# A change to a kernel

A Trainium2 kernel in raw Bass. Each change is traced through the code before it is run; then its result is given, and at the end why.

## The inputs

From the reference program:

~~~python
D_MODEL = 1024
BATCH = 1
SEQ = 256
DEPTH = 1
DEC_BATCH = 8
DEC_SEQ = 1
PAST_LEN = 2048
PAGE_SIZE = 128
N_BRANCH = 4
BR_WIDTH = D_MODEL // 2
N_GROUPS = 4
GROUP_CH = BR_WIDTH // N_GROUPS
CHUNK = 128
CONV_B_WIDTH = 3
POOL_WINDOWS = (2, 4, 8, 16)
POOL_STATE = max(POOL_WINDOWS) - 1
CONF_WIDTH = 31
N_EXPERTS = 64
TOP_K = 8
N_EXPERT_GROUPS = 8
TOPK_GROUPS = 4
D_EXPERT = D_MODEL // 4
D_SHARED = D_EXPERT
ROUTED_SCALE = 2.5
EPS = 1e-6
A_COLS = 2 * BR_WIDTH
B_COLS = 3 * BR_WIDTH
C_COLS = BR_WIDTH
D_COLS = 2 * BR_WIDTH
G_COLS = N_BRANCH * D_MODEL
IN_COLS = A_COLS + B_COLS + C_COLS + D_COLS + G_COLS
IN_SPLITS = (A_COLS, A_COLS + B_COLS, A_COLS + B_COLS + C_COLS, A_COLS + B_COLS + C_COLS + D_COLS)
kernel_name = "hybrid_gated_conv_pool_chunkmlp_moe_decoder_step"
~~~

The reference program's inputs, by name, type and shape:

~~~text
x_prompt: float32 [1, 256, 1024]
x_sample: float32 [8, 1, 1024]
state_conv: float32 [1, 8, 2, 512]
state_pool: float32 [1, 8, 15, 512]
state_conf: float32 [1, 8, 30, 512]
c_prompt: float32 [1, 1024]
c_sample: float32 [8, 1024]
ada_w: float32 [1, 1024, 6144]
ada_b: float32 [1, 6144]
norm1_g: float32 [1, 1024]
norm2_g: float32 [1, 1024]
w_in: float32 [1, 1024, 8192]
sgu_ln_g: float32 [1, 512]
sgu_ln_b: float32 [1, 512]
sgu_w: float32 [1, 4, 128, 128]
sgu_b: float32 [1, 4, 128]
conv_w: float32 [1, 3, 512]
pool_w: float32 [1, 4, 128, 128]
pool_scale: float32 [1, 512]
conf_w: float32 [1, 31, 512]
conf_b: float32 [1, 512]
conf_ln_g: float32 [1, 512]
conf_ln_b: float32 [1, 512]
w_branch: float32 [1, 4, 512, 1024]
w_out: float32 [1, 1024, 1024]
router_w: float32 [1, 1024, 64]
router_bias: float32 [1, 64]
e_gate: float32 [1, 64, 1024, 256]
e_up: float32 [1, 64, 1024, 256]
e_down: float32 [1, 64, 256, 1024]
s_gate: float32 [1, 1024, 256]
s_up: float32 [1, 1024, 256]
s_down: float32 [1, 256, 1024]
final_g: float32 [1024]
~~~

## The kernel

This version passes the check below. Parts that the changes do not touch are left out, as marked.

~~~python
from contextlib import ExitStack
import numpy as np
import concourse.bass as bass
from concourse import mybir
F32 = mybir.dt.float32
F32R = mybir.dt.float32r
I32 = mybir.dt.int32
BF16 = mybir.dt.bfloat16
ALU = mybir.AluOpType
ACT = mybir.ActivationFunctionType
AX = mybir.AxisListType
P = 128
D = 1024
KT = D // P
BR = D // 2
CT = BR // P
SEQ = 256
NS = 8
TOK = SEQ + NS
TILES = [(0, P), (P, P), (2 * P, NS)]
NC_ROWS = NS + 1
HC, HP, HF = 2, 15, 30
NE = 64
NG = 8
TOPG = 4
FE = D // 4
EPS = 1e-6
ROUTED_SCALE = 2.5
BLK = 512
UNIT = BLK // 2
ADA_TILE = 32
ADA_COLS = BLK // 4
# ... lines 33 to 41 left out
SPLIT_AT = {u: i for i, u in enumerate(SPLIT)}
FIRST_UNIT = SPLIT[0]
K_HALVES = SPLIT[0:2]
FIRST_BRANCH = SPLIT_AT["win", 8 + 2 * BR_ORDER[0], 0]
PER_BRANCH = 6
AHEAD = 4
# ... lines 48 to 54 stand in the diff
def jobs_of_mixer():
    out = ["cT", ("ada_first", 0)] + [("hT", m) for m in range(KT // 2)] + ["hT_samples", "prow0", ("modT", 0)]
    for kind, j in BLOCKS:
# ... lines 58 to 66 left out
        elif kind == "win":
# ... lines 68 to 73 left out
        elif kind == "br":
# ... lines 75 to 99 left out
CAP = P
ROUNDS = -(-TOK // CAP)
UNROLL = 4
NPARAM = 8
HALF = CAP // 2
QUARTER = CAP // 4
# ... lines 106 to 110 left out
ROWS_OF_JOB = (CAP, QUARTER, HALF, QUARTER)
ROWS_OF_LIGHT_JOB = (QUARTER, HALF, QUARTER, HALF)
ROWS_OF_FIRST_JOB = (CAP, CAP, QUARTER, HALF)
# ... lines 114 to 116 left out
LAST = NE // UNROLL - 1
LOOP_FROM = LIGHT_FIRST + 2
LAST_FULL = LIGHT_FIRST + FULL_GROUPS
LOOP_TO = LAST - 2
SHARED_IN = {1: (0,), 2: (1,)}
SUM_BANKS = (5, 6, 0, 5, 6, 0, 5, 0)
SHEETS = 2 * LAST + 3
# ... lines 124 to 129 stand in the diff
def bass_decoder_step(nc, x_prompt, x_sample, state_conv, state_pool, state_conf, c_prompt, c_sample,
                      ada_w, ada_b, norm1_g, norm2_g, w_in, sgu_ln_g, sgu_ln_b, sgu_w, sgu_b,
                      conv_w, pool_w, pool_scale, conf_w, conf_b, conf_ln_g, conf_ln_b,
                      w_branch, w_out, router_w, router_bias, e_gate, e_up, e_down,
                      s_gate, s_up, s_down, final_g,
                      y_prompt, y_sample, conv_p, pool_p, conf_p, conv_s, pool_s, conf_s, chunk_v_s,
                      h_table, y_even, y_odd):
    with ExitStack() as ctx:
# ... lines 138 to 149 left out
        psum = ctx.enter_context(nc.psum_tensor("psum", [P, NBANK, 512], F32))
# ... lines 151 to 172 left out
        x_sb = sb("x_sb", [P, 3, D])
        xn = sb_twin("xn", [P, 3, D])
        hT = sb_twin("hT", [P, KT, TOK])
        mod_room = sb_twin("mod_room", [P, 4 * D])
        mod = mod_room[0:NC_ROWS, :]
        bc = sb_twin("bc", [P, 4, D])
# ... lines 179 to 202 left out
        ident = sb("ident", [P, P])
# ... lines 204 to 209 left out
        st = sb("st", [P, 3, 8])
# ... lines 211 to 227 left out
        epsc = sb("epsc", [P, 1])
# ... lines 229 to 235 left out
        zeros = sb("zeros", [P, P])
# ... lines 237 to 249 left out
        y_rows = mT[:, :, :].rearrange("p k t -> p (k t)")[:, 0:2 * D].rearrange("p (b d) -> p b d", b=2)
# ... lines 251 to 262 left out
        accT = in_mid(KT * TOK).rearrange("p (c t) -> p c t", c=KT)
# ... lines 264 to 268 left out
        xnf = xn[:, :, :].rearrange("p t d -> p (t d)")
# ... lines 270 to 277 left out
        m_samples = poolH.rearrange("p c s h -> p (c s h)")[:, 0:KT * (SAMPLE_TILE + NS)].rearrange("p (k m) -> p k m", k=KT)
# ... lines 279 to 282 left out
        to_token = hTf[:, 1536:1536 + 2 * TOK].rearrange("p (a t) -> p a t", a=2)
# ... lines 284 to 286 left out
        rest = slot_gate[:, :, 0, :]
        sh_silu = mTf[:, 0:2 * TOK].rearrange("p (j t) -> p j t", j=2)
# ... lines 289 to 295 stand in the diff
        bank_free = [sem(f"bank_free{b}") for b in range(NBANK)]
        ring_full = [sem(f"ring_full{s}") for s in range(RING)]
        ada_full = [sem(f"ada_full{s}") for s in range(KT)]
        names = """cnt_ready ld_c ya_ready v_stored row_out rows_spread sh_load ld_mod2 consts tables_zero x2_sq
                   sh_down_load h2_stored up_done down_done x_xt x_w tokens_in to_token_ready bank3_copied bank4_gated sum_full sum_taken token_taken acc_gated last_sum x_fin x_gated x_added
# ... lines 301 to 307 stand in the diff
                   v_std y_hi_ready dn_ready yd_ready mrg_ready m_hi_ready
                   silu_ready x_silu fin_red fin_sq dve_chain slab_used first_half_used first_mod_ready sg_used  xgt_act xgt_dve actT_ready sort_in sort_rank job_ready ld_prow x_shift""".split()
        S = {n: sem(n) for n in names}
# ... lines 311 to 324 left out
        def rows_of(i, t, n, a, b):
            return mod[0:n, i * D + a:i * D + b] if t == 2 else bc[0:n, i, a:b]
# ... lines 327 to 329 left out
        def unit_source(kind, j, h):
            if kind == "br":
                return w_branch[0, j, :, h * BLK:(h + 1) * BLK].rearrange("(k p) n -> p k n", p=P)
# ... lines 333 to 366 left out
        def rows_used(i, j):
            if isinstance(i, int) and i == 0:
                return ROWS_OF_FIRST_JOB[j]
            if last_group(i):
                return QUARTER
            return (ROWS_OF_LIGHT_JOB if light_group(i) else ROWS_OF_JOB)[j]
# ... lines 373 to 392 left out
        def rows_at(i, j):
            at = place_of(i, j)[1]
            return slice(at, at + rows_used(i, j))
# ... lines 396 to 399 left out
        def next_sheet(i, j):
            if j == UNROLL - 1:
                return None if isinstance(i, int) and i == LAST else (i + 1, 0)
# ... lines 403 to 419 left out
        def slots_of(i, j):
            return max(rows_used(i, j), HALF)
        gate_v = e_gate[0].rearrange("e (p k) f -> e p (k f)", k=KT)
# ... lines 423 to 428 stand in the diff
        def extra_passes(eng, longest, step, prepare=None, finish=None):
            with eng.If(longest > CAP):
# ... lines 431 to 439 left out
        def _(sp):
            sp.dma_start(crow[0:NS], c_sample).then_inc(S["ld_c"], 16)
            sp.dma_start(crow[NS:NC_ROWS], c_prompt).then_inc(S["ld_c"], 16)
            def load(dst, src, name):
                sp.dma_start(dst, src).then_inc(S[name], 16)
            def load_ada(j):
                src = ada_w[0, :, j * BLK:(j + 1) * BLK].rearrange("(k p) n -> p k n", p=P)
# ... lines 447 to 496 left out
            for t0, p, a in ((0, P, 2), (SEQ, NS, 1)):
                sp.dma_start(y_odd[t0:t0 + p * a].rearrange("(p a) (b c) -> p (a b) c", p=p, c=P),
                             zeros[0:p, :].unsqueeze(1).to_broadcast([p, a * KT, P])).then_inc(S["tables_zero"], 16)
# ... lines 500 to 544 left out
            def extra(r, job, n):
                sp.wait_ge(S["x_xt"], n + 1)
                e = sp.value_load(order_i[0:1, bass.ds(job, 1)], min_val=0, max_val=NE - 1)
                for at, view in ((0, gate_v), (2048, up_v), (4096, down_v)):
# ... lines 549 to 564 stand in the diff
            def link(ins):
                n_chain[0] += 1
                ins.then_inc(S["pool_chain"], 1)
                pool.wait_ge(S["pool_chain"], n_chain[0])
            g = nc.gpsimd
            link(g.memset(ident[:], 0.0))
            g.affine_select(out=ident[:], in_=ident[:], compare_op=ALU.not_equal, fill=1.0, base=0,
                            pattern=[[-1, P]], channel_multiplier=1).then_inc(S["consts"], 1)
            g.memset(xn[:, 2, :], 0.0)
            g.memset(zeros[:], 0.0)
# ... lines 575 to 619 left out
            def spread(i):
# ... lines 621 to 623 left out
                if i == 2:
                    pool.wait_ge(S["g2_rows"], 1)
                if i in (1, 3):
                    pool.wait_ge(S["st_stored"], 6 * 16)
                g.dma_start(h_table[i:i + 1], mod[NS:NC_ROWS, i * D:(i + 1) * D]).then_inc(S["row_out"], 16)
                pool.wait_ge(S["row_out"], 16 * (i + 1))
                need(pool, S["rows_spread"], 16 * i)
                g.dma_start(bc[:, i, :], h_table[i:i + 1, :].to_broadcast([P, D])).then_inc(S["rows_spread"], 16)
# ... lines 632 to 634 left out
            for m, t in enumerate(MIX_ORDER):
                t0, n = TILES[t]
                pool.wait_ge(S["h2_ready"], m + 1)
                g.dma_start(h_table[t0:t0 + n], xn[0:n, t, :]).then_inc(S["h2_stored"], 16)
# ... lines 639 to 658 left out
            g.dma_start(fing, final_g.rearrange("(a d) -> a d", a=1).to_broadcast([P, D])).then_inc(S["ld_fin"], 16)
# ... lines 660 to 662 left out
            for i in range(LOOP_FROM):
                body(i)
            with pool.Fori(LOOP_FROM, LOOP_TO) as i:
# ... lines 666 to 671 stand in the diff
                g.indirect_dma_start(out=xg[0], out_offset=None, in_=h_table,
                                     in_offset=bass.IndirectOffsetOnAxis(ap=idx[:, 0, 0:1].bitcast(mybir.dt.uint32), axis=0),
                                     bounds_check=last_token, oob_is_err=False).then_inc(S["x_gat"], 16)
                pool.wait_ge(S["x_y"], n + 1)
                pool.sem_inc(S["dma_may_go"], 1)
                g.indirect_dma_start(out=y_odd, out_offset=bass.IndirectOffsetOnAxis(ap=idx[:, 0, 0:1].bitcast(mybir.dt.uint32), axis=0),
                                     in_=y_rows[:, 0, :], in_offset=None,
# ... lines 679 to 685 left out
        def _(pe):
            mm = nc.tensor.matmul
# ... lines 688 to 750 left out
            pe.wait_ge(S["x_norm"], 3)
# ... lines 752 to 765 left out
            def first_columns(half, cs, ks):
# ... lines 767 to 771 left out
                for k in ks:
                    pe.wait_ge(S["h_split"], CT * half + k + 1)
# ... lines 774 to 828 left out
            pe.wait_ge(S["v_ready"], 1)
            pe.wait_ge(S["ws_ready"], 1)
# ... lines 831 to 836 left out
            pe.wait_ge(S["ld_param"], NPARAM * 16)
            pe.wait_ge(S["pooled_ready"], CT)
# ... lines 839 to 841 left out
            for n, k in enumerate(BR_ORDER):
                if n == 3:
                    pe.wait_ge(S["dconv_ready"], 1)
# ... lines 845 to 849 left out
                if n == 3:
                    pe.wait_ge(S["sq_ready"], 1)
# ... lines 852 to 869 left out
            def turn_h(t):
                t0, n = TILES[t]
# ... lines 872 to 877 left out
            def mix(t, j, h, ks):
                t0, n = TILES[t]
# ... lines 880 to 908 left out
            def logits(out, t, ks):
                t0, n = TILES[t]
# ... lines 911 to 1042 left out
            def down(i, j):
# ... lines 1044 to 1048 left out
                if in_last:
                    pe.wait_ge(S["ys_act"], 2 * UNROLL * LAST + j)
                    pe.wait_ge(S["ys_dve"], 2 * UNROLL * LAST + j)
                else:
                    need(pe, S["ys_dve"], 2 * e - 1)
                if rows_used(i, j) == QUARTER:
                    for f in range(2):
                        for q in range(4):
                            if f == 0 and q == 2 and not in_last:
                                need(pe, S["ys_dve"], 2 * e)
                            last = mm(psum[q * QUARTER:(q + 1) * QUARTER, 3 + q // 2, 0:FE], a[:, f, 0:QUARTER], w[:, f, q * FE:(q + 1) * FE],
                                      start=(f == 0), stop=(f == 1), tile_position=(0, q * QUARTER))
                            if f and q % 2:
                                last.then_inc(S["down_done"], 1)
                elif rows_used(i, j) == CAP:
                    for h in range(2):
                        if h and not in_last:
                            need(pe, S["ys_dve"], 2 * e)
                        for f in range(2):
                            last = mm(psum[:, 3 + h, :], a[:, f, :], w[:, f, h * BLK:(h + 1) * BLK], start=(f == 0), stop=(f == 1))
                        last.then_inc(S["down_done"], 1)
                else:
                    if not in_last:
                        need(pe, S["ys_dve"], 2 * e)
                    for f in range(2):
                        left = mm(psum[HALF:CAP, 3, :], a[:, f, 0:HALF], w[:, f, 0:BLK], start=(f == 0), stop=(f == 1), tile_position=(0, HALF))
                        if f:
                            left.then_inc(S["down_done"], 1)
                        right = mm(psum[0:HALF, 4, :], a[:, f, 0:HALF], w[:, f, BLK:], start=(f == 0), stop=(f == 1), tile_position=(0, 0))
# ... lines 1078 to 1087 stand in the diff
                elif isinstance(i, int) and i == 1:
                    sheets, jobs, tokens = ((0, 0),), UNROLL, 3
                else:
                    sheets, jobs, tokens = ((1, 0), (0, 1)), UNROLL * i, in_tokens(i - 1, 1)
                pe.wait_ge(S["to_token_ready"], tokens)
                pe.wait_ge(S["ys_dve"], 2 * jobs)
# ... lines 1094 to 1097 left out
                for c in range(KT):
# ... lines 1099 to 1101 left out
                    for f in shared_in(i):
                        mm(out, sh_dn[:, f, c * P:(c + 1) * P], sh_actT[:, f, :], start=(f == shared_in(i)[0]), stop=False)
                    for b, a in sheets:
                        for y in y_sheets[b]:
                            last = mm(out, as_r(y[:, c * P:(c + 1) * P]), as_r(to_token[:, a, :]),
                                      start=((b, a) == sheets[0] and y is y_sheets[b][0] and not shared_in(i)),
                                      stop=((b, a) == sheets[-1] and y is y_sheets[b][1]))
                    last.then_inc(S["sum_full"], 1)
            def turn_sums(t, h):
                pe.wait_ge(S["acc_gated"], h + 1)
                for c in range(4):
                    mm(psum[:, LAST_BANKS[t][h], c * P:(c + 1) * P], accT[:, 4 * h + c, t * P:(t + 1) * P], ident[:, :],
                       start=(c == 0), stop=False)
# ... lines 1115 to 1124 stand in the diff
                turn_act(LAST, UNROLL - 1)
                turn_sums(1, 0)
                down(LAST, UNROLL - 1)
# ... lines 1128 to 1142 stand in the diff
                    pi, pj = (i if j else i - 1), (j - 1) % UNROLL
                    if not prev:
                        up(i, j, range(4))
# ... lines 1146 to 1177 left out
            body(LAST, last=True)
            last_sums()
            def extra(r, e, n):
                pe.wait_ge(S["x_oh"], n + 1)
                for t in range(3):
                    rhs = tab_job[:, t, :, :].rearrange("p e c -> p (e c)")[:, bass.ds(LISTC * e, LISTC)]
                    last = mm(psum[:, LIST_BANK, 0:LISTC], oh_job[:, 0, t, :], rhs, start=(t == 0), stop=(t == 2))
# ... lines 1185 to 1191 left out
                for k in range(KT):
                    last = mm(psum[:, 0, :], xgT[0][:, k, :], w_gu[0][:, k], start=(k == 0), stop=(k == KT - 1))
                last.then_inc(S["x_gu"], 1)
                pe.wait_ge(S["x_act"], n + 1)
                for h in range(2):
                    last = turn(psum[:, 2, h * P:(h + 1) * P], act[:, 0, h:FE:2], P)
                last.then_inc(S["x_tact"], 1)
                pe.wait_ge(S["x_actT"], n + 1)
                for h in range(2):
                    for f in range(2):
# ... lines 1202 to 1207 stand in the diff
            def link(ins):
                n_chain[0] += 1
                ins.then_inc(S["act_chain"], 1)
                ac.wait_ge(S["act_chain"], n_chain[0])
            def load(dst, src, name):
                ac.dma_start(dst, src).then_inc(S[name], 16)
            F = nc.scalar.activation
            load(x_sb[:, 0:2, :], x_prompt[0].rearrange("(t p) d -> p t d", p=P), "ld_x")
            load(x_sb[0:NS, 2, :], x_sample[:, 0, :], "ld_x")
# ... lines 1217 to 1223 left out
            F(crow[:, :], crow[:, :], ACT.Silu).then_inc(S["c_silu"], 1)
            def row_norm(src_sem, value, done):
                ac.wait_ge(src_sem, value)
                for t, (t0, n) in enumerate(TILES):
                    last = F(xn[0:n, t, :], x_sb[0:n, t, :], ACT.Square, accum_out=st[0:n, t, 0:1])
                link(last)
                F(st[:, :, 1], st[:, :, 0], ACT.Sqrt, scale=1.0 / D, bias=epsc[:, 0:1]).then_inc(done, 1)
# ... lines 1231 to 1233 left out
            def split_until(end):
                for m in range(n_split[0], min(end, 2 * len(SPLIT))):
# ... lines 1236 to 1238 left out
                    if u == ("out", 0, 0):
                        ac.wait_ge(S["dconv_ready"], 1)
# ... lines 1241 to 1248 left out
                    F(as_r(high(u, q)), low(u, q), ACT.Copy).then_inc(S["w_hi"], 1)
# ... lines 1250 to 1252 left out
            def h_high(k):
                ac.wait_ge(S["h_prompt"], k + 1)
                ac.wait_ge(S["h_ready"], k + 1)
                F(as_r(hT_hi[:, k, :]), hT[:, k, :], ACT.Copy).then_inc(S["h_hi"], 1)
# ... lines 1257 to 1263 left out
            for half in range(2):
                split_until(2 * half + 1)
                ac.wait_ge(S["g1_ready"], half + 1)
                for k in range(4 * half, 4 * half + 4):
                    await_freed(ac, ("hT", k // 2))
                    F(hT[:, k, 0:SEQ], hT[:, k, 0:SEQ], ACT.Identity, scale=G1[:, k, NS:NC_ROWS], bias=S1[:, k, NS:NC_ROWS]).then_inc(S["h_prompt"], 1)
# ... lines 1270 to 1284 left out
            def state_rows(name, rows, h, prompt, sample):
# ... lines 1286 to 1288 left out
                ac.dma_start(prompt[0, 0], rows[0:h, :]).then_inc(S["st_stored"], 16)
                ac.dma_start(sample[0, :, h - 1, :], rows[h:h + NS, :]).then_inc(S["st_stored"], 16)
            z_out(1, ACT.Gelu, lambda c: v_cols[:, c, :], None)
            z_out(7, ACT.Sigmoid, lambda c: tmpT[:, c, :], None)
            for c in range(CT):
                while_pe_on("win", 6, c // 2, c % 2)
                if c == 1:
                    ac.wait_ge(S["v_mean"], 1)
                    F(st[:, :, 6], st[:, :, 5], ACT.Sqrt, bias=epsc[:, 0:1]).then_inc(S["v_std"], 1)
# ... lines 1298 to 1300 left out
            ac.wait_ge(S["v_ready"], 1)
# ... lines 1302 to 1308 left out
            def split_y(n, k):
# ... lines 1310 to 1317 left out
                F(as_r(y_hi), ybr[:, k], ACT.Copy).then_inc(S["y_hi_ready"], 1)
            def merged_high(q):
                ac.wait_ge(S["mrg_ready"], q + 1)
                F(as_r(m_samples[:, 2 * q:2 * q + 2, 0:NS]), mT[:, 2 * q:2 * q + 2, SEQ:TOK], ACT.Copy)
                F(as_r(m_hi[:, 2 * q:2 * q + 2, 0:SEQ]), mT[:, 2 * q:2 * q + 2, 0:SEQ], ACT.Copy).then_inc(S["m_hi_ready"], 1)
            for n, k in enumerate(BR_ORDER):
                if n < 3:
                    split_y(n, k)
                else:
                    await_freed(ac, "cmean")
                    F(tmpT[:, :, :], dcv[:, :, :], ACT.Square).then_inc(S["sq_ready"], 1)
                for d in range(KT):
# ... lines 1330 to 1337 left out
                    if n == 3 and d == 3:
                        ac.wait_ge(S["dn_ready"], 1)
                        for c in range(CT):
                            F(ybr[:, 3, c, :], dcv[:, c, :], ACT.Silu, scale=col(c, R_CLNG), bias=col(c, R_CLNB)).then_inc(S["yd_ready"], 1)
# ... lines 1342 to 1348 left out
            def h2_out(t):
                t0, n = TILES[t]
# ... lines 1351 to 1353 left out
            for m, t in enumerate(MIX_ORDER):
                t0, n = TILES[t]
                ac.wait_ge(S["x2_ready"], X2_AT[t])
                link(F(squares[0:n, :], x_sb[0:n, t, :], ACT.Square, accum_out=st[0:n, t, 0:1]))
                F(st[0:n, t, 1:2], st[0:n, t, 0:1], ACT.Sqrt, scale=1.0 / D, bias=epsc[0:n, 0:1]).then_inc(S["x2_sq"], 1)
# ... lines 1359 to 1375 left out
            def rows_out(i, s):
                ac.wait_ge(S["xt_done"], sheet_of(i, s) + 1)
                need(ac, S["up_done"], jobs_before_buffer(i, s))
                F(xgT[buffer_of(i, s)][:, 0:4, :], psum[:, 5, :].rearrange("p (k c) -> p k c", k=4), ACT.Copy).then_inc(S["xgt_act"], 1)
            def act_out(i, j):
# ... lines 1381 to 1385 left out
                F(actT[:, j % 2, :, 0:n], psum[:, 2, 0:at].rearrange("p (h c) -> p h c", h=2)[:, :, 0:n], ACT.Copy).then_inc(S["actT_ready"], 1)
            def gate_out(i, j):
                e = UNROLL * i + j
                n = slots_of(i, j)
                width = P if rows_used(i, j) == QUARTER else FE
                ac.wait_ge(S["up_done"], e + 1)
                need(ac, S["act_ready"], e - 1)
                F(silu[0:n, j % 2, 0:width], psum[CAP - n:CAP, j % 2, 0:width], ACT.Silu).then_inc(S["silu_ready"], 1)
            def y_out(i, j):
                e = UNROLL * i + j
                n, rows = rows_used(i, j), rows_at(i, j)
                high = y_sheets[buffer_of(i, place_of(i, j)[0])][0]
                if not first_group(i):
                    ac.wait_ge(S["sum_full"], KT * (i + 1))
                elif j > 1:
                    ac.wait_ge(S["sum_full"], KT)
                for h in range(2):
                    ac.wait_ge(S["down_done"], 2 * e + 1 + h)
                    if n == QUARTER:
                        for q in (2 * h, 2 * h + 1):
                            last = F(as_r(high[rows, q * FE:(q + 1) * FE]), psum[q * n:(q + 1) * n, 3 + h, 0:FE], ACT.Copy)
                    else:
                        p0 = CAP - n if h == 0 else 0
                        last = F(as_r(high[rows, h * BLK:(h + 1) * BLK]), psum[p0:p0 + n, 3 + h, :], ACT.Copy)
# ... lines 1410 to 1416 stand in the diff
                        if q == 2:
# ... lines 1418 to 1429 stand in the diff
                    prev = not (first and j == 0)
                    pi, pj = (i if j else i - 1), (j - 1) % UNROLL
# ... lines 1432 to 1438 left out
                    elif prev:
# ... lines 1440 to 1451 left out
            for i in range(LOOP_TO, LAST):
                body(i)
            longest = longest_list(ac)
            body(LAST, last=True)
            act_out(LAST, UNROLL - 1)
            raw_out(UNROLL - 1)
            def extra(r, e, n):
                ac.wait_ge(S["x_gu"], n + 1)
                F(silu[:, 0, :], psum[:, 0, 0:FE], ACT.Silu).then_inc(S["x_silu"], 1)
                ac.wait_ge(S["x_tact"], n + 1)
# ... lines 1462 to 1472 stand in the diff
            V = nc.vector
            def mark(ins):
# ... lines 1475 to 1477 left out
            def link(ins):
                ve.wait_ge(S["dve_chain"], mark(ins))
# ... lines 1480 to 1486 left out
            V.reciprocal(rc[:], rc[:])
            link(V.tensor_scalar(tokid[:], tokid[:], -BIG, None, ALU.add))
            V.tensor_copy(tab[:, :, :, 0], tokid[:].unsqueeze(2).to_broadcast([P, 3, NE]))
# ... lines 1490 to 1492 left out
            link(V.tensor_tensor(ident_two[:], ident[:, 0:NE], ident[:, NE:P], ALU.add))
# ... lines 1494 to 1532 left out
            def h_low(k):
                ve.wait_ge(S["h_hi"], k + 1)
                V.tensor_tensor(as_r(hT[:, k, :]), hT[:, k, :], as_r(hT_hi[:, k, :]).bitcast(F32), ALU.subtract).then_inc(S["h_split"], 1)
            def h_samples(k):
# ... lines 1537 to 1539 left out
                V.tensor_tensor(hT[:, k, SEQ:TOK], hT[:, k, SEQ:TOK], S1[:, k, 0:NS], ALU.add).then_inc(S["h_ready"], 1)
            ve.wait_ge(S["x_sq"], 1)
            link(V.reciprocal(st[:, :, 2], st[:, :, 1]))
            for t, (t0, n) in enumerate(TILES):
                V.tensor_scalar(xn[0:n, t, :], x_sb[0:n, t, :], st[0:n, t, 2:3], None, ALU.mult).then_inc(S["x_norm"], 1)
# ... lines 1545 to 1582 left out
            def pooled(c):
# ... lines 1584 to 1586 left out
                for r in range(c + 1):
                    d = 1 << r
                    dst = sums[:, r % 2, :]
# ... lines 1590 to 1602 left out
                V.scalar_tensor_tensor(ybr[:, 2, c, SEQ:], part, 1.0 / win, new, ALU.mult, ALU.subtract).then_inc(S["pooled_ready"], 1)
# ... lines 1604 to 1614 left out
            ve.wait_ge(S["ld_param"], NPARAM * 16)
            for c in range(CT):
                last = V.tensor_scalar(wdiag[:, c, :], ident[0:NS, 0:NS], w00[:, c:c + 1], None, ALU.mult)
            last.then_inc(S["ws_ready"], 1)
# ... lines 1619 to 1641 left out
            for c in range(CT):
# ... lines 1643 to 1647 left out
                if c == 2:
                    last.then_inc(S["v_ready"], 1)
# ... lines 1650 to 1683 left out
            def merged_low(q):
# ... lines 1685 to 1687 left out
                V.tensor_tensor(as_r(mT[:, d:d + 2, 0:SEQ]), mT[:, d:d + 2, 0:SEQ], as_r(m_hi[:, d:d + 2, 0:SEQ]).bitcast(F32), ALU.subtract).then_inc(S["m_split"], 2)
# ... lines 1689 to 1693 left out
            for n, k in enumerate(BR_ORDER):
# ... lines 1695 to 1697 left out
                for d in range(KT):
# ... lines 1699 to 1704 left out
                    if n == 3 and d == 2:
                        await_freed(ve, "cvar")
                        link(V.reciprocal(stat[:, 1, :], stat[:, 0, :]))
                        V.tensor_tensor(dcv[:, :, :], dcv[:, :, :], stat[:, 1:2, :].to_broadcast([P, CT, TOK]), ALU.mult).then_inc(S["dn_ready"], 1)
# ... lines 1709 to 1718 left out
                if n == 2:
                    ve.wait_ge(S["dve_chain"], n_chain[0])
                    ve.sem_inc(S["dconv_ready"], 1)
                for d in range(KT):
# ... lines 1723 to 1726 left out
                    if d == 3:
                        ada_out(5 + 2 * n)
                        if n == 2:
                            await_freed(ve, ("ada", 9))
                            V.scalar_tensor_tensor(mod[:, 2 * D:3 * D], mod[:, 2 * D:3 * D], 1.0, bc[0:NC_ROWS, 2, :], ALU.add, ALU.mult).then_inc(S["g2_rows"], 1)
# ... lines 1732 to 1748 left out
            for t, j in MIX_JOBS:
                t0, n = TILES[t]
# ... lines 1751 to 1760 left out
                V.tensor_tensor(x_sb[0:n, t, a], x_sb[0:n, t, a], xn[0:n, t, a], ALU.add).then_inc(S["x2_ready"], 1)
# ... lines 1762 to 1767 left out
                V.scalar_tensor_tensor(xn[0:n, t, :], xn[0:n, t, :], st[0:n, t, 2:3], rows_of(1, t, n, 0, D), ALU.mult, ALU.add).then_inc(S["h2_ready"], 1)
            def by_group(ap):
                return ap.rearrange("p t (g e) -> p t g e", g=NG)
            def route(ts):
# ... lines 1772 to 1801 left out
                V.tensor_tensor(sel[:, ts], sel[:, ts], valid[:, ts].unsqueeze(2).to_broadcast([P, n, NE]), ALU.mult).then_inc(S["sel_ready"], 1)
# ... lines 1803 to 1864 left out
            def rows_out_of_last(s):
                rows = slice(HALF, CAP) if s == 0 else slice(0, HALF)
                return V.tensor_scalar(idx[rows, s, :], zeros[rows, 0:1], BIG, None, ALU.add)
            def take_tokens(i):
# ... lines 1869 to 1871 left out
                if last_group(i):
                    V.tensor_copy(token_of[0:HALF, 0:1], idx[0:HALF, 0, :])
                    V.tensor_copy(token_of[HALF:CAP, 0:1], idx[HALF:CAP, 1, :]).then_inc(S["token_taken"], 1)
# ... lines 1875 to 1897 left out
            def y_out(i, j):
                e = UNROLL * i + j
                n, rows = rows_used(i, j), rows_at(i, j)
                high, low = y_sheets[buffer_of(i, place_of(i, j)[0])]
                for h in range(2):
                    ve.wait_ge(S["ys_act"], 2 * e + 1 + h)
                    if n == QUARTER:
                        parts = [(psum[q * n:(q + 1) * n, 3 + h, 0:FE], slice(q * FE, (q + 1) * FE)) for q in (2 * h, 2 * h + 1)]
                    else:
                        p0 = CAP - n if h == 0 else 0
# ... lines 1908 to 1910 left out
                    last.then_inc(S["ys_dve"], 1)
            def gated_out(j):
                e = UNROLL * LAST + j
                n, a, rows = rows_used(LAST, j), 0, rows_at(LAST, j)
                ve.wait_ge(S["down_done"], 2 * e + 2)
                ve.wait_ge(S["sum_full"], KT * (LAST + 1))
# ... lines 1917 to 1923 left out
                last.then_inc(S["bank4_gated"], 1)
                ve.wait_ge(S["bank3_copied"], j + 1)
# ... lines 1926 to 1930 left out
                last.then_inc(S["ys_dve"], 1)
# ... lines 1932 to 1936 left out
            def add_sums(i):
                for c in range(KT):
                    ve.wait_ge(S["sum_full"], KT * i + c + 1)
                    out = psum[:, sum_bank(c), 0:TOK]
                    if first_group(i):
                        V.tensor_copy(accT[:, c, :], out).then_inc(S["sum_taken"], 1)
                    else:
                        V.tensor_tensor(accT[:, c, :], accT[:, c, :], out, ALU.add).then_inc(S["sum_taken"], 1)
# ... lines 1945 to 2018 left out
            def gate_sums():
                await_freed(ve, "gateT")
                ve.wait_ge(S["sum_taken"], KT * (LAST + 1))
                for h in range(2):
                    a = slice(4 * h, 4 * h + 4)
                    V.tensor_tensor(accT[:, a, 0:SEQ], accT[:, a, 0:SEQ], gate_col[:, a].unsqueeze(2).to_broadcast([P, 4, SEQ]), ALU.mult).then_inc(S["acc_gated"], 1)
# ... lines 2025 to 2051 left out
            for i in range(2, LOOP_FROM):
                body(i)
            with ve.Fori(LOOP_FROM, LOOP_TO) as i:
# ... lines 2055 to 2060 stand in the diff
            def shift_smaller():
                for j in range(FIXED, UNROLL):
                    V.tensor_scalar(posm_job[:, :, j], posm_job[:, :, j], float(CAP - rows_used(0, j)), None, ALU.add)
                by_job = posm_job[:, :, UNROLL:].rearrange("p t (i j) -> p t i j", j=UNROLL)
                for a, b, kinds in ((0, LIGHT_FIRST, ROWS_OF_LIGHT_JOB), (LIGHT_FIRST, LAST_FULL, ROWS_OF_JOB), (LAST - 1, LAST, (QUARTER,) * UNROLL)):
                    for j, rows in enumerate(kinds):
                        last = V.tensor_scalar(by_job[:, :, a:b, j], by_job[:, :, a:b, j], float(CAP - rows), None, ALU.add)
                last.then_inc(S["x_shift"], 1)
                ve.wait_ge(S["x_shift"], 1)
            def extra(r, e, n):
                for t in range(3):
                    last = V.tensor_scalar(oh_job[:, 0, t, :], row_order[0][:], posm_job[:, t, bass.ds(e, 1)], float(-CAP * r), ALU.subtract, ALU.is_equal)
# ... lines 2073 to 2079 left out
                ve.wait_ge(S["x_silu"], n + 1)
                V.scalar_tensor_tensor(act[:, 0, :], psum[:, 0, FE:2 * FE], gcol[:, 0, :], silu[:, 0, :], ALU.mult, ALU.mult).then_inc(S["x_act"], 1)
                ve.wait_ge(S["x_dn"], n + 1)
# ... lines 2083 to 2118 stand in the diff
        "w_branch", "w_out", "router_w", "router_bias", "e_gate", "e_up", "e_down",
        "s_gate", "s_up", "s_down", "final_g"]
_OUTS = [(1, SEQ, D), (NS, 1, D), (1, 1, HC, BR), (1, 1, HP, BR), (1, 1, HF, BR),
         (1, NS, HC, BR), (1, NS, HP, BR), (1, NS, HF, BR), (1, NS, 1, BR)]
def kernel(**inputs):
# ... lines 2124 to 2131 left out
    for i, shape in enumerate(_OUTS):
# ... lines 2133 to 2135 left out
    args.append(nc.dram_tensor("y_odd", (TOK, D), F32, kind="Internal").ap())
# ... lines 2137 to 2139 left out
~~~

## The check

Each version is built for the chip and then run in the instruction-level simulator with its race detector on. The run must end, and the outputs must be finite and agree with the reference within bounds. A version can fail by a data race, a semaphore race, a deadlock, NaN or inf, wrong values, a read of memory that it has not written, or a refusal by the build. The simulator fills memory that was never written with NaN and refuses most reads of bytes that still belong to an earlier tile.

## Change 1, to the kernel above

~~~diff
--- before.py
+++ after.py
@@ -48,7 +48,7 @@
 BEHIND = 3
 MIX_JOBS = ((2, 0), (0, 0), (2, 1), (0, 1), (1, 0), (1, 1))
 MIX_ORDER = (2, 0, 1)
-FINAL_ORDER = (0, 1, 2)
+FINAL_ORDER = (0, 2, 1)
 X2_AT = {t: MIX_JOBS.index((t, 1)) + 1 for t in MIX_ORDER}
 LIST_BANK = 7
 STATE_BEHIND = {3: ["st_conf"], 5: ["st_conv"], 2: ["st_pool"]}
@@ -124,6 +124,7 @@
 LAST_BANKS = ((5, 6), (0, 1))
 SAMPLE_BANK = LIST_BANK
 SAMPLE_TILE = 32
+SAMPLE_PARTS = 4
 SLOTF = 2 * KT * FE + 2 * D
 LISTC = 6
 TOK_HI = 256
@@ -289,7 +290,9 @@
         sh_actT = bc[:, 0, 0:2 * TOK].rearrange("p (j t) -> p j t", j=2)
         sh_part = mod_room[:, 2 * D:2 * D + BLK]
         sh_dn = mod_room[:, 0:2 * D].rearrange("p (j n) -> p j n", j=2)
-        raw_rows = mod_room[:, 0:2 * D].rearrange("p (a d) -> p a d", a=2)
+        raw_rows = mod_room[:, 0:D]
+        part_x, part_gate, part_fing, part_gated = [mod_room[:, D + n * FE:D + (n + 1) * FE] for n in range(4)]
+        same_sample = mod_room[:, 3 * D - P:3 * D]
         fing = bc[:, 1, :]
         oh = bc[:, 1, 0:6 * P].rearrange("p (b t c) -> p b t c", b=2, t=3)
         bank_full = [sem(f"bank_full{b}") for b in range(NBANK)]
@@ -301,7 +304,7 @@
                    fin_ready out_done pool_chain ld_stage wg_masked states_done w_hi w_lo h2_ready
                    lst_ready idx_ready xt_done dma_may_go ys_act ys_dve x2_ready
                    ld_fin x_idx x_gat x_y x_sc st_stored c_silu
-                   x_norm h_split v_ready ws_ready ld_param pooled_ready g2_rows dconv_ready sq_ready
+                   parts_zero parts_ready same_ready part_sq part_summed x_norm h_split v_ready ws_ready ld_param pooled_ready g2_rows dconv_ready sq_ready
                    y_split m_split sel_ready h_raw oh_ready list_done act_ready
                     tact_done x_oh x_list x_xgt x_gu x_act x_tact x_actT
                    x_dn act_chain ld_x x_sq g1_ready h_prompt h_ready h_hi v_mean
@@ -423,6 +426,8 @@
         up_v = e_up[0].rearrange("e (p k) f -> e p (k f)", k=KT)
         down_v = e_down[0].rearrange("e (p j) n -> e p (j n)", j=2)
         fin_y, fin_extra = [wexp[:, r, 0:3 * D].rearrange("p (t d) -> p t d", t=3) for r in (1, 2)]
+        def sample_parts():
+            return [(slice(SAMPLE_TILE * q, SAMPLE_TILE * q + NS), slice(q * FE, (q + 1) * FE)) for q in range(SAMPLE_PARTS)]
         def longest_list(eng):
             eng.wait_ge(S["cnt_ready"], 1)
             return eng.value_load(cnt_i[0:1, 0:1], min_val=0, max_val=TOK)
@@ -549,16 +554,21 @@
                     sp.dma_start(wexp[:, 0, at:at + 2048], view[bass.ds(e, 1)].rearrange("e p n -> (e p) n")).then_inc(S["x_w"], 16)
             def load_added():
                 sp.wait_ge(S["x_sc"], 16 * NE * (ROUNDS - 1))
-                for t, (t0, n) in enumerate(TILES):
+                for t, (t0, n) in enumerate(TILES[:2]):
                     sp.dma_start(fin_extra[0:n, t], y_odd[t0:t0 + n]).then_inc(S["x_fin"], 16)
+                for rows, a in sample_parts():
+                    sp.dma_start(fin_extra[rows, 2, 0:FE], y_odd[SEQ:TOK, a]).then_inc(S["x_fin"], 16)
             sp.wait_ge(S["down_done"], 2 * NE)
             extra_passes(sp, longest_list(sp), extra, finish=load_added)
             for m, t in enumerate(FINAL_ORDER):
                 t0, n = TILES[t]
                 sp.wait_ge(S["fin_ready"], m + 1)
-                dst = y_sample[:, 0, :] if t == 2 else y_prompt[0, t0:t0 + n, :]
-                sp.dma_start(dst, x_sb[0:n, t, :]).then_inc(S["out_done"], 16)
-            sp.wait_ge(S["out_done"], 3 * 16)
+                if t == 2:
+                    for rows, a in sample_parts():
+                        sp.dma_start(y_sample[:, 0, a], part_x[rows]).then_inc(S["out_done"], 16)
+                else:
+                    sp.dma_start(y_prompt[0, t0:t0 + n, :], x_sb[0:n, t, :]).then_inc(S["out_done"], 16)
+            sp.wait_ge(S["out_done"], (2 + SAMPLE_PARTS) * 16)
         @block.gpsimd
         def _(pool):
             n_chain = [0]
@@ -666,6 +676,10 @@
                 body(i)
             for i in range(LOOP_TO, LAST):
                 body(i)
+            pool.wait_ge(S["parts_zero"], 1)
+            for rows, a in sample_parts():
+                g.dma_start(part_x[rows], x_sb[0:NS, 2, a]).then_inc(S["parts_ready"], 16)
+                g.dma_start(part_gate[rows], mod[0:NS, 3 * D + a.start:3 * D + a.stop]).then_inc(S["parts_ready"], 16)
             def extra(r, e, n):
                 pool.wait_ge(S["x_idx"], n + 1)
                 pool.sem_inc(S["dma_may_go"], 1)
@@ -1078,10 +1092,12 @@
                     right.then_inc(S["down_done"], 1)
             def last_sum(t, h):
                 t0, n = TILES[t]
-                out = psum[SAMPLE_TILE * h:SAMPLE_TILE * h + n, SAMPLE_BANK, :] if t == 2 else psum[:, LAST_BANKS[t][h], :]
-                y = raw_rows if t == 2 else y_rows
-                return mm(out, to_token[:, 0, t0:t0 + n], y[:, 0, h * BLK:(h + 1) * BLK], start=False, stop=True,
-                          tile_position=(0, SAMPLE_TILE * h if t == 2 else 0))
+                return mm(psum[:, LAST_BANKS[t][h], :], to_token[:, 0, t0:t0 + n], y_rows[:, 0, h * BLK:(h + 1) * BLK], start=False, stop=True)
+            def last_sum_of_samples():
+                for rows, a in sample_parts():
+                    last = mm(psum[rows, SAMPLE_BANK, 0:FE], to_token[:, 0, SEQ:TOK], raw_rows[:, a], start=False, stop=True,
+                              tile_position=(0, rows.start))
+                return last
             def sums(i):
                 if first_group(i):
                     sheets, jobs, tokens = ((0, 0), (1, 1)), 2, 2
@@ -1115,10 +1131,12 @@
             def turn_first_sums():
                 pe.wait_ge(S["lst_ready"], NE)
                 pe.wait_ge(S["sum_taken"], KT * (LAST + 1))
+                for a in range(2):
+                    mm(psum[:, SAMPLE_BANK, a * P:(a + 1) * P], zeros[:, :], zeros[:, :], start=(a == 0), stop=False)
                 for c in range(KT):
-                    p0 = SAMPLE_TILE * (c // 4)
-                    mm(psum[p0:p0 + NS, SAMPLE_BANK, (c % 4) * P:(c % 4 + 1) * P], accT[:, c, SEQ:TOK], ident[:, :],
-                       start=(c % 4 == 0), stop=False, tile_position=(0, p0))
+                    p0 = SAMPLE_TILE * (c // 2)
+                    mm(psum[p0:p0 + NS, SAMPLE_BANK, (c % 2) * P:(c % 2 + 1) * P], accT[:, c, SEQ:TOK], ident[:, :],
+                       start=False, stop=False, tile_position=(0, p0))
                 for h in range(2):
                     turn_sums(0, h)
             def last_sums():
@@ -1128,15 +1146,14 @@
                 pe.wait_ge(S["act_ready"], NE)
                 turn_sums(1, 1)
                 pe.wait_ge(S["to_token_ready"], in_tokens(LAST, 0))
-                for t in FINAL_ORDER:
-                    for h in (1, 0):
-                        if t == 2:
-                            pe.wait_ge(S["ys_act"], 2 * UNROLL * LAST + UNROLL)
-                        elif h:
-                            pe.wait_ge(S["bank4_gated"], UNROLL)
-                        else:
-                            pe.wait_ge(S["ys_dve"], 2 * UNROLL * LAST + UNROLL)
-                        last_sum(t, h).then_inc(S["last_sum"], 1)
+                pe.wait_ge(S["bank4_gated"], UNROLL)
+                last_sum(0, 1).then_inc(S["last_sum"], 1)
+                pe.wait_ge(S["ys_dve"], 2 * UNROLL * LAST + UNROLL)
+                last_sum(0, 0).then_inc(S["last_sum"], 1)
+                pe.wait_ge(S["ys_act"], 2 * UNROLL * LAST + UNROLL)
+                last_sum_of_samples().then_inc(S["last_sum"], 1)
+                for h in (1, 0):
+                    last_sum(1, h).then_inc(S["last_sum"], 1)
             def body(i, first=False, last=False):
                 for j in range(UNROLL):
                     prev = not (first and j == 0)
@@ -1202,6 +1219,9 @@
                         last = mm(psum[:, 3 + h, :], actT[:, 0, f, :], w_dn[0][:, f, h * BLK:(h + 1) * BLK], start=(f == 0), stop=(f == 1))
                 last.then_inc(S["x_dn"], 1)
             extra_passes(pe, longest, extra)
+            pe.wait_ge(S["same_ready"], 1)
+            pe.wait_ge(S["part_sq"], 1)
+            mm(psum[:, SAMPLE_BANK, 0:1], same_sample, st[:, 2, 0:1], start=True, stop=True).then_inc(S["part_summed"], 1)
         @block.scalar
         def _(ac):
             n_chain = [0]
@@ -1410,7 +1430,7 @@
                     last.then_inc(S["ys_act"], 1)
             def raw_out(j):
                 e = UNROLL * LAST + j
-                n, a, rows = rows_used(LAST, j), 0, rows_at(LAST, j)
+                n, rows = rows_used(LAST, j), rows_at(LAST, j)
                 ac.wait_ge(S["down_done"], 2 * e + 1)
                 if n == QUARTER:
                     for q in range(4):
@@ -1418,12 +1438,12 @@
                             last.then_inc(S["bank3_copied"], 1)
                             ac.wait_ge(S["down_done"], 2 * e + 2)
                             ac.wait_ge(S["bank4_gated"], j + 1)
-                        last = F(raw_rows[rows, a, q * FE:(q + 1) * FE], psum[q * n:(q + 1) * n, 3 + q // 2, 0:FE], ACT.Copy)
+                        last = F(raw_rows[rows, q * FE:(q + 1) * FE], psum[q * n:(q + 1) * n, 3 + q // 2, 0:FE], ACT.Copy)
                 else:
-                    F(raw_rows[rows, a, 0:BLK], psum[CAP - n:CAP, 3, :], ACT.Copy).then_inc(S["bank3_copied"], 1)
+                    F(raw_rows[rows, 0:BLK], psum[CAP - n:CAP, 3, :], ACT.Copy).then_inc(S["bank3_copied"], 1)
                     ac.wait_ge(S["down_done"], 2 * e + 2)
                     ac.wait_ge(S["bank4_gated"], j + 1)
-                    last = F(raw_rows[rows, a, BLK:D], psum[0:n, 4, :], ACT.Copy)
+                    last = F(raw_rows[rows, BLK:D], psum[0:n, 4, :], ACT.Copy)
                 last.then_inc(S["ys_act"], 1)
             def body(i, first=False, last=False):
                 for j in range(UNROLL):
@@ -1462,11 +1482,17 @@
                 F(actT[:, 0], psum[:, 2, 0:2 * P].rearrange("p (h c) -> p h c", h=2), ACT.Copy).then_inc(S["x_actT"], 1)
             extra_passes(ac, longest, extra, finish=lambda: ac.wait_ge(S["x_added"], 1))
             F(sqrt_first[:], epsc[:], ACT.Sqrt)
-            for m, t in enumerate(FINAL_ORDER):
-                n = TILES[t][1]
-                ac.wait_ge(S["fin_red"], m + 1)
-                link(F(xn[0:n, t, :], x_sb[0:n, t, :], ACT.Square, accum_out=st[0:n, t, 0:1]))
-                F(st[0:n, t, 1:2], st[0:n, t, 0:1], ACT.Sqrt, scale=1.0 / D, bias=epsc[0:n, 0:1]).then_inc(S["fin_sq"], 1)
+            def prompt_norm(t):
+                link(F(xn[:, t, :], x_sb[:, t, :], ACT.Square, accum_out=st[:, t, 0:1]))
+                F(st[:, t, 1:2], st[:, t, 0:1], ACT.Sqrt, scale=1.0 / D, bias=epsc[:, 0:1]).then_inc(S["fin_sq"], 1)
+            ac.wait_ge(S["fin_red"], 1)
+            prompt_norm(0)
+            ac.wait_ge(S["fin_red"], 2)
+            F(xn[:, 2, 0:FE], part_x, ACT.Square, accum_out=st[:, 2, 0:1]).then_inc(S["part_sq"], 1)
+            ac.wait_ge(S["part_summed"], 1)
+            F(st[:, 2, 1:2], psum[:, SAMPLE_BANK, 0:1], ACT.Sqrt, scale=1.0 / D, bias=epsc[:, 0:1]).then_inc(S["fin_sq"], 1)
+            ac.wait_ge(S["fin_red"], 3)
+            prompt_norm(1)
         @block.vector
         def _(ve):
             n_chain = [0]
@@ -2055,6 +2081,16 @@
                 body(i)
             for i in range(LOOP_TO, LAST):
                 body(i)
+            ve.wait_ge(S["sum_full"], KT * 3)
+            ve.wait_ge(S["ld_fin"], 16)
+            V.memset(mod_room[:, D:D + 2 * FE], 0.0).then_inc(S["parts_zero"], 1)
+            for q in range(SAMPLE_PARTS):
+                rows = slice(SAMPLE_TILE * q, SAMPLE_TILE * (q + 1))
+                last = V.tensor_copy(part_fing[rows], fing[rows, q * FE:(q + 1) * FE])
+            link(last)
+            link(V.tensor_reduce(same_sample[:, 0:SAMPLE_TILE], ident[:, :].rearrange("p (q m) -> p m q", q=SAMPLE_PARTS), AX.X, ALU.add))
+            V.tensor_copy(same_sample[:, SAMPLE_TILE:].rearrange("p (q m) -> p q m", m=SAMPLE_TILE),
+                          same_sample[:, 0:SAMPLE_TILE].unsqueeze(1).to_broadcast([P, SAMPLE_PARTS - 1, SAMPLE_TILE])).then_inc(S["same_ready"], 1)
             longest = longest_list(ve)
             body(LAST, last=True)
             gated_out(UNROLL - 1)
@@ -2083,36 +2119,39 @@
                 V.tensor_copy(y_rows[:, 0, :].rearrange("p (b n) -> p b n", b=2), psum[:, 3:5, :]).then_inc(S["x_y"], 1)
                 ve.wait_ge(S["x_sc"], 16 * n + 16)
             def add_extra():
-                ve.wait_ge(S["x_fin"], 3 * 16)
-                for t, (t0, n) in enumerate(TILES):
-                    V.tensor_tensor(fin_extra[0:n, t], fin_extra[0:n, t], rows_of(3, t, n, 0, D), ALU.mult).then_inc(S["x_gated"], 1)
-                    ve.wait_ge(S["x_gated"], t + 1)
-                    last = V.tensor_tensor(x_sb[0:n, t, :], x_sb[0:n, t, :], fin_extra[0:n, t], ALU.add)
+                ve.wait_ge(S["x_fin"], (2 + SAMPLE_PARTS) * 16)
+                places = [(fin_extra[:, t], bc[:, 3, :], x_sb[:, t, :]) for t in range(2)]
+                places += [(fin_extra[rows, 2, 0:FE], part_gate[rows], part_x[rows]) for rows, a in sample_parts()]
+                for m, (y, by, x) in enumerate(places):
+                    V.tensor_tensor(y, y, by, ALU.mult).then_inc(S["x_gated"], 1)
+                    ve.wait_ge(S["x_gated"], m + 1)
+                    last = V.tensor_tensor(x, x, y, ALU.add)
                 last.then_inc(S["x_added"], 1)
                 ve.wait_ge(S["x_added"], 1)
             ve.wait_ge(S["dve_chain"], n_chain[0])
-            for m, t in enumerate(FINAL_ORDER):
-                n = TILES[t][1]
-                for h in (1, 0):
-                    a = slice(h * BLK, (h + 1) * BLK)
-                    ve.wait_ge(S["last_sum"], 2 * m + 2 - h)
-                    if t == 2:
-                        p0 = SAMPLE_TILE * h
-                        last = V.tensor_tensor(fin_y[0:n, t, a], psum[p0:p0 + n, SAMPLE_BANK, :], rows_of(3, t, n, a.start, a.stop), ALU.mult)
-                    else:
-                        last = V.tensor_tensor(x_sb[0:n, t, a], x_sb[0:n, t, a], psum[0:n, LAST_BANKS[t][h], :], ALU.add)
-                if t == 2:
-                    link(last)
-                    last = V.tensor_tensor(x_sb[0:n, t, :], x_sb[0:n, t, :], fin_y[0:n, t], ALU.add)
-                last.then_inc(S["fin_red"], 1)
+            def add_prompts(t, h):
+                a = slice(h * BLK, (h + 1) * BLK)
+                return V.tensor_tensor(x_sb[:, t, a], x_sb[:, t, a], psum[:, LAST_BANKS[t][h], :], ALU.add)
+            ve.wait_ge(S["last_sum"], 1)
+            add_prompts(0, 1)
+            ve.wait_ge(S["last_sum"], 2)
+            add_prompts(0, 0).then_inc(S["fin_red"], 1)
+            ve.wait_ge(S["last_sum"], 3)
+            ve.wait_ge(S["parts_ready"], 2 * SAMPLE_PARTS * 16)
+            link(V.tensor_tensor(part_gated, psum[:, SAMPLE_BANK, 0:FE], part_gate, ALU.mult))
+            V.tensor_tensor(part_x, part_x, part_gated, ALU.add).then_inc(S["fin_red"], 1)
+            ve.wait_ge(S["last_sum"], 4)
+            add_prompts(1, 1)
+            ve.wait_ge(S["last_sum"], 5)
+            add_prompts(1, 0).then_inc(S["fin_red"], 1)
             ve.wait_ge(S["fin_red"], 3)
             extra_passes(ve, longest, extra, shift_smaller, add_extra)
             ve.wait_ge(S["ld_fin"], 16)
             for m, t in enumerate(FINAL_ORDER):
-                n = TILES[t][1]
                 ve.wait_ge(S["fin_sq"], m + 1)
-                link(V.reciprocal(st[0:n, t, 2:3], st[0:n, t, 1:2]))
-                V.scalar_tensor_tensor(x_sb[0:n, t, :], x_sb[0:n, t, :], st[0:n, t, 2:3], fing[0:n, :], ALU.mult, ALU.mult).then_inc(S["fin_ready"], 1)
+                link(V.reciprocal(st[:, t, 2:3], st[:, t, 1:2]))
+                x, by = (part_x, part_fing) if t == 2 else (x_sb[:, t, :], fing)
+                V.scalar_tensor_tensor(x, x, st[:, t, 2:3], by, ALU.mult, ALU.mult).then_inc(S["fin_ready"], 1)
 _INS = ["x_prompt", "x_sample", "state_conv", "state_pool", "state_conf", "c_prompt", "c_sample",
         "ada_w", "ada_b", "norm1_g", "norm2_g", "w_in", "sgu_ln_g", "sgu_ln_b", "sgu_w", "sgu_b",
         "conv_w", "pool_w", "pool_scale", "conf_w", "conf_b", "conf_ln_g", "conf_ln_b",
~~~

### Trace

1. Hunks in order.
   - `FINAL_ORDER` becomes (0, 2, 1), and `SAMPLE_PARTS = 4` is added.
   - `raw_rows` shrinks to `mod_room[:, 0:D]`. Four pieces of 256 columns take D..2D, and `same_sample` takes columns 2944..3072.
   - Five semaphores are added, plus `sample_parts()`.
   - SP: sample rows of `fin_extra`, output stores and the `out_done` total.
   - Pool: eight copies into `part_x` and `part_gate`.
   - PE: sample sum in four column tiles of bank 7, zero matmuls, reordered last sums, and a final matmul with `same_sample`.
   - ACT: `raw_out` indices and the norm order.
   - DVE: preparation before `body(LAST)`, extras, final adds and final scaling.

2. Layout. With D=1024 and FE=256, `part_x` is 1024..1280, `part_gate` 1280..1536, `part_fing` 1536..1792 and `part_gated` 1792..2048. `raw_rows` is 0..1024, `sh_part` 2048..2560, `same_sample` 2944..3072, and gate row 3 of `mod` 3072..4096. These do not overlap. The old `raw_rows` used only a=0, so its live bytes are unchanged.

3. Is `sh_dn` (0..2048) still being read when DVE clears 1024..1536? Its second half is read in `sums(2)`, since `SHARED_IN` is {1: (0,), 2: (1,)}. Each `sums(i)` adds KT=8 to `sum_full`, so `sums(2)` ends at 24, and DVE waits `KT * 3` = 24. The increment sits on the last matmul of each c, so the reads are finished. Row 2 of `mod`, partly overwritten by `same_sample`, served the second norm on DVE and `spread(2)`, both far earlier. Other aliases of these columns would be in left-out lines.

4. Could the new DVE waits hang? `sum_full` 24 needs PE groups 0 to 2, and DVE has passed group LAST-1. Pool issues the `fing` load before `body(0)`, and DVE's groups need Pool's gathers. `ld_fin` therefore arrives. Pool waits `parts_zero` after its own last body, and DVE sends it before `body(LAST)` with no need of a later Pool step. No cycle appears.

5. Pool copies. Source `x_sb[0:NS, 2, a]` was last written by the residual add at `x2_ready`; nothing printed writes it before the end. Source `mod[0:NS, 3D+a]` is gate data prepared long before. The memset carries `parts_zero`, so the copies follow the zeros. The increments total 4 × 2 × 16 = 128, and DVE waits `2 * SAMPLE_PARTS * 16` = 128, the full count. Partitions outside 0..7, 32..39, 64..71 and 96..103 keep zeros in both pieces.

6. `same_sample`. Reducing `ident` viewed as `p m q` over q gives 1 where p mod 32 = m, shape [P, 32]. `link` completes it, then three copies fill columns 32..127. The value is [p mod 32 = c mod 32], and the final matmul sums the four quadrant parts of each sample into every one of its rows. `part_fing` is copied quadrant by quadrant with columns q*256, matching `sample_parts()`.

7. Bank 7 before the sums. The zero matmul a=0 has `start=True` on 128 partitions and clears the whole bank's bits, as the Trainium skill's PSUM page says, then writes columns 0..127. The a=1 matmul has clear bits and overwrites 128..255. Transposes then run c=0..7 at p0 = 0, 0, 32, 32, 64, 64, 96, 96, columns 0 or 128, adding to zero. For c=5, p0=64 and columns 128..255 are feature 640, and part 2 covers 512..767, so it matches. `last_sum_of_samples` adds `raw_rows[:, a]` at the same places. All 128 × 256 cells that `part_gated` reads have been written. Row tile stays 0 and K=128, so different row tiles never share the bank. List readers of bank 7 are covered by `lst_ready` NE.

8. Were PE waits lost? `bank4_gated` 4 precedes (0,1), the full `ys_dve` precedes (0,0), and the full `ys_act` precedes the samples. The (1,h) sums come later on the same queue and use the same `y_rows`, so they are covered. Increments are 1: (0,1), 2: (0,0), 3: samples, 4: (1,1), 5: (1,0). DVE waits 1, 2, 3, 4, 5 for exactly those.

9. DVE final. `part_gated` is linked before `part_x` is added. `fin_red` is 1 for tile 0, 2 for samples and 3 for tile 1. ACT waits 1, 2, 3 in that order. `add_prompts` reads banks 5, 6, 0, 1 after their sums.

10. Is the last bank 7 matmul able to collide with DVE? `part_sq` follows `fin_red` 2, which follows the linked read of bank 7. PE waits `part_sq` and `same_ready`, then writes column 0 with `start=True`. ACT reads it only after `part_summed`. `st[:, 2, 0:1]` is written on all partitions from a fully defined `part_x`. Empty rows give sqrt(eps), whose reciprocal is finite.

11. The ACT square now writes `xn[:, 2, 0:FE]` on 128 partitions instead of 8. Could a live alias in `xnf` be hit? PE's remaining sums read `to_token` (in `hTf`), `y_rows` (in `mT`) and banks; `accT` was turned before them. In an extras run ACT first waits `x_added`, after every list use. The aliases of `xnf` are in left-out lines; no printed reader remains.

12. Extras. SP gives 2 + 4 loads, and DVE waits 96 on `x_fin`. `places` has six entries, `x_gated` is waited 1 to 6, and both inputs of each op start in one quadrant. The `fin_extra` rows match `part_gate` and `part_x`.

13. Output. `fin_sq` is raised for 0, 2, 1, as DVE's `FINAL_ORDER` expects. `fin_ready` 2 releases four stores of [8, 256] from `part_x`. The total is (2+4)*16 = 96, equal to the six stores.

14. Operands. DVE and ACT each take one PSUM input at most, DMAs touch no PSUM, and tile positions 0, 32, 64, 96 match output starts. `zeros` is written by Pool at the start, long ordered before group LAST.

15. Weighing. No fault was found. The riskiest access is DVE's 128-partition read of bank 7, closed by the two zero matmuls with `start=(a == 0)`. Next is the clear over `sh_dn`, closed by `ve.wait_ge(S["sum_full"], KT * 3)`. Remaining doubt lies in unseen aliases of `xn` and `mod_room`. The forecast is a pass.

Verdict before the run: it passes the check (chance of passing: 82 in 100).

### Result

The version passed the check.

## Why change 1 passed

A near version failed with a data race:

~~~text
RaceCondition: Serialization hazard (Pool instruction with Q7 core 2 reading SBUF partitions 32-47 then Pool instruction with Q7 core 0 reading SBUF partitions 32-47): the earlier instruction completes at semaphore $241 >= 256 and engine Pool has only waited for $241 >= 240 when the current instruction issues; two Q7 cores both reading, or both writing, the same 16 SBUF partitions at the same time can corrupt data and hang the Pool engine (seen on trn2 hardware). Make the Pool engine wait for the earlier instruction's completion before it issues the current one.
Earlier instruction:
[cut]
~~~

From that version to this one:

~~~diff
--- before.py
+++ after.py
@@ -305,5 +305,5 @@
                    lst_ready idx_ready xt_done dma_may_go ys_act ys_dve x2_ready
                    ld_fin x_idx x_gat x_y x_sc st_stored c_silu
-                   parts_ready same_ready part_sq part_summed x_norm h_split v_ready ws_ready ld_param pooled_ready g2_rows dconv_ready sq_ready
+                   parts_zero parts_ready same_ready part_sq part_summed x_norm h_split v_ready ws_ready ld_param pooled_ready g2_rows dconv_ready sq_ready
                    y_split m_split sel_ready h_raw oh_ready list_done act_ready
                     tact_done x_oh x_list x_xgt x_gu x_act x_tact x_actT
@@ -677,11 +677,5 @@
             for i in range(LOOP_TO, LAST):
                 body(i)
-            pool.wait_ge(S["sum_full"], KT * 3)
-            pool.wait_ge(S["ld_fin"], 16)
-            g.memset(mod_room[:, D:D + 2 * FE], 0.0)
-            for q in range(SAMPLE_PARTS):
-                rows = slice(SAMPLE_TILE * q, SAMPLE_TILE * (q + 1))
-                last = g.tensor_copy(part_fing[rows], fing[rows, q * FE:(q + 1) * FE])
-            link(last)
+            pool.wait_ge(S["parts_zero"], 1)
             for rows, a in sample_parts():
                 g.dma_start(part_x[rows], x_sb[0:NS, 2, a]).then_inc(S["parts_ready"], 16)
@@ -2088,4 +2082,11 @@
             for i in range(LOOP_TO, LAST):
                 body(i)
+            ve.wait_ge(S["sum_full"], KT * 3)
+            ve.wait_ge(S["ld_fin"], 16)
+            V.memset(mod_room[:, D:D + 2 * FE], 0.0).then_inc(S["parts_zero"], 1)
+            for q in range(SAMPLE_PARTS):
+                rows = slice(SAMPLE_TILE * q, SAMPLE_TILE * (q + 1))
+                last = V.tensor_copy(part_fing[rows], fing[rows, q * FE:(q + 1) * FE])
+            link(last)
             link(V.tensor_reduce(same_sample[:, 0:SAMPLE_TILE], ident[:, :].rearrange("p (q m) -> p m q", q=SAMPLE_PARTS), AX.X, ALU.add))
             V.tensor_copy(same_sample[:, SAMPLE_TILE:].rearrange("p (q m) -> p q m", m=SAMPLE_TILE),
~~~

The easiest place to break was the preparation of `part_x`, `part_gate` and `part_fing`. The passing version does it on the Vector engine, so no new Pool compute instruction follows Pool's bodies: Pool only waits `parts_zero` and issues plain DMAs.

The near version put `g.memset` and four `g.tensor_copy` calls on Pool. Each copy covers 32 partitions starting at `SAMPLE_TILE * q`. The message gives the deciding rule: two Q7 cores must not both read the same 16 partitions at once, and the Pool engine must wait for the earlier instruction. Cores count from the operand's start, so the copy with q=1, starting at 32, has core 0 reading partitions 32-47. An instruction starting at 0 has core 2 reading them.

The printed part of the message names no pair. The later one is the q=1 copy: core 0 reads partitions 32-47 only in an instruction that starts at 32, and among the lines that differ only this copy does so. The earlier one is likely an indirect DMA of Pool's left-out body reading its indices, since its semaphore steps from 240 to 256. The near version's waits on `sum_full` and `ld_fin` did not cover it.

With `V.memset(...).then_inc(S["parts_zero"], 1)` and the `V.tensor_copy` loop, those reads are not made by Q7 cores. The zeros still precede Pool's copies through `parts_zero`, and `sum_full` at 24 still ends the `sh_dn` reads. The hazard is real on trn2; no chip run of this kernel is shown.

The trace in hindsight. Steps 3 to 5 carry most of the part of the forecast that concerns this preparation: the `sum_full` wait at 24, `parts_zero` before the copies, and 4 × 2 × 16 = 128. They show data order but never ask which engine may do the preparation; the Q7 core hazard that broke the near version is not considered.

Step 6 is false at "then three copies fill columns 32..127": one `V.tensor_copy` fills them, broadcasting to `SAMPLE_PARTS - 1` = 3 blocks. The contents stated are right.

Step 11, and the aliases in step 3, rested on left-out lines; the pass settles those doubts for the simulator's check only.

To carry over. When partition-offset compute is added to Pool after instructions that start at another partition, map each operand's Q7 cores from its own start and check that Pool has waited for the earlier instruction's full completion count.
